# A change to a kernel

A Trainium2 kernel in Tile. Each change is traced through the code before it is run; then its result is given, and at the end why.

## The inputs

From the reference program:

~~~python
D_MODEL = 1024
BATCH = 1
SEQ = 256
DEPTH = 1
HEAD_DIM = 64
W_BR = D_MODEL // 2
N_BRANCH = 3
H_A = W_BR // HEAD_DIM
MOBA_BLOCK = 256
MOBA_TOPK = 3
MOBA_QCHUNK = 32
DIL_PAIRS = ((128, 1), (512, 4), (2048, 16))
N_DIL = len(DIL_PAIRS)
H_B = W_BR // HEAD_DIM
DIL_QCHUNK = 64
H_C = W_BR // HEAD_DIM
KV_C = 2
SWA_WINDOW = 128
N_BUCKETS = 32
REL_MAX_DIST = 2048
H_TOT = H_A + N_DIL * H_B + H_C
OFF_A = 0
OFF_B = H_A
OFF_C = H_A + N_DIL * H_B
EPS = 1e-6
NEG_INF = -1e30
SPLIT_SIZES = ([W_BR] * 4
               + [N_DIL * W_BR] * 3 + [W_BR]
               + [W_BR, KV_C * HEAD_DIM, KV_C * HEAD_DIM, W_BR]
               + [N_BRANCH * D_MODEL])
C_IN = int(sum(SPLIT_SIZES))
SPLIT_POINTS = [int(v) for v in np.cumsum(SPLIT_SIZES)[:-1]]
D_MIX = D_MODEL
ATTN_HEADS = (D_MIX // 2) // HEAD_DIM
ATTN_DIM = ATTN_HEADS * HEAD_DIM
CONV_DIM = D_MIX - ATTN_DIM
CONV_K = 3
IDX_HEADS = 8
IDX_DIM = 64
IDX_SCALE = (IDX_DIM ** -0.5) * (IDX_HEADS ** -0.5)
def setup_inputs(seed=0):
    out = dict(first_inputs(seed))
    for name, value in second_inputs(seed + 1).items():
        if name != "x":
            out[name + "_2"] = value
    return out
def setup_inputs(seed=0):
    import zlib
    import numpy as np
    out = dict(_drawn_inputs(seed))
    spreads = {}
    factors = {'ln_g': 3.984,
     'qk_g': 5.259,
     'sinks': 56.136,
     'norm1_g_2': 8.825,
     'q_norm_g_2': 64.0,
     'k_norm_g_2': 64.0,
     'kidx_norm_g_2': 48.888,
     'norm2_g_2': 8.0,
     'w_router_2': 3.931,
     'router_bias_2': 8.0,
     'w1_2': 3.971,
     'w3_2': 3.718,
     'w2_2': 3.7,
     'ws1_2': 3.541,
     'ws3_2': 3.36,
     'ws2_2': 3.353}
    for name, (base, spread) in spreads.items():
        noise = np.random.default_rng([zlib.crc32(name.encode()), seed]).standard_normal(out[name].shape)
        drawn = base * np.exp(spread * noise) if base else spread * noise
        out[name] = __import__('jax').numpy.asarray(drawn.astype(out[name].dtype))
    for name, factor in factors.items():
        out[name] = (out[name] * factor).astype(out[name].dtype)
    return out
~~~

## The kernel

This version passes the check below. Parts that the changes do not touch are left out, as marked.

~~~python
import math
from contextlib import ExitStack
import numpy as np
import concourse.bacc as bacc
import concourse.bass as bass
import concourse.tile as tile
from concourse import mybir
from concourse.bass_utils import run_bass_kernel_spmd
F32 = mybir.dt.float32
F32R = mybir.dt.float32r
I32 = mybir.dt.int32
AF = mybir.ActivationFunctionType
OP = mybir.AluOpType
AX = mybir.AxisListType
PSUM = bass.MemoryType.PSUM
DRAM = bass.MemoryType.DRAM
S = 256
D = 1024
KD = 8
NE = 64
BIG = 1e30
EPS = 1e-6
NREL = 384
QA, KA, VA, GA = 0, 512, 1024, 1536
QB, KB, VB, GB = 2048, 3584, 5120, 6656
QC, KC, VC, GC = 7168, 7680, 7808, 7936
GT = 8448
# ... lines 28 to 31 left out
    def add(name, c, idx):
        names.append((name, c))
        cols.append(idx[256 * c:256 * c + 256])
# ... lines 35 to 59 left out
ADA_EXTRA = (12, 24, 36)
POOL_PART, ROPE_CI, REL_CI, ADA_CI = 1024, 40, 2, 0
ATTN_SM, ATTN_PT, ATTN_STEP, ATTN_PV, ATTN_PACE, PTS_BUFS = 1, 2, 2, 1, (1, 1, 1), 3
STOP = False
RAW_BC, L2_KIWI, TM_K = 6, 0, (4, 6)
ADA_LAG, ADA_SKIP = 3, ()
# ... lines 66 to 102 left out
CM = {}
# ... lines 104 to 108 left out
CMW = _o
NSLOT = 2048
NB = 96
S2_BUFS = 28
SP_BUFS = 6
VEC = {}
# ... lines 115 to 120 left out
VECW = _o
def pk(w):
    n, c = w.shape
    return np.ascontiguousarray(w.reshape(n // 128, 128, c).transpose(1, 0, 2))
def cols(v):
    return v.reshape(-1, 128).T
# ... lines 127 to 144 left out
    def w13(w1, w3):
        e = w1.shape[0]
        z = np.concatenate([w1, w3], 2)
        return np.ascontiguousarray(z.reshape(e, KD, 128, 512).transpose(0, 2, 1, 3)).reshape(e, 128, -1)
    def w2p(w):
        e = w.shape[0]
        return np.ascontiguousarray(w.reshape(e, 2, 128, 1024).transpose(0, 2, 1, 3)).reshape(e, 128, -1)
# ... lines 152 to 174 left out
class Build:
    def __init__(self, tc, a, out, dbg=None):
        self.tc, self.nc, self.a, self.out, self.dbg = tc, tc.nc, a, out, dbg or {}
        self.flip = 0
        self.turn = {}
    def rot(self, pool, shape, dt, tag, bufs):
        i = self.turn.get(tag, 0)
        self.turn[tag] = (i + 1) % bufs
        return pool.tile(shape, dt, tag=f"{tag}_{i}", name=tag, bufs=1)
    def debug(self, name, t, at=None):
        if name in self.dbg:
            d = self.dbg[name] if at is None else self.dbg[name][:, at]
            self.nc.sync.dma_start(d, t)
    def copy(self, out, in_):
        self.flip ^= 1
        if self.flip:
            self.nc.scalar.activation(out, in_, AF.Copy)
        else:
            self.nc.vector.tensor_copy(out, in_)
    def behind(self, instructions):
        es = ExitStack()
        for i in instructions:
            es.enter_context(self.tc.issue_after(i))
        return es
    def fetch(self, src):
        n = src.shape[-1]
        raw = self.rot(self.wp, [128, 2048], F32, "raw", 3)[:, 0:n]
        self.last_load = self.nc.sync.dma_start(raw, src).ins
        return raw
# ... lines 204 to 217 left out
    def prime(self):
        a = self.a
        self.todo = ([a["w_in"][i] for i in range(len(L1_NAMES))] + [a["w_branch"][m] for m in range(8)]
                     + [a["w_out"][m] for m in range(4)] + [a["w_in2"][i] for i in range(len(L2_NAMES))]
                     + [a["w_out2"][m] for m in range(4)]
                     + [a["ws13"][:, 0:2048], a["ws13"][:, 2048:4096], a["ws2"]])
        self.hold = ()
        self.pool_part = POOL_PART
        self.ready = []
    def ahead(self):
        if self.todo:
            self.ready.append(self.split(self.fetch(self.todo.pop(0))))
    def weight(self):
        if len(self.ready) < 2:
            self.ahead()
        return self.ready.pop(0)
    def rsqrt(self, src, n, mul, dst, e=None):
        nc = self.nc
        e = e or nc.vector
        v = self.tiny.tile([128, 16], F32, tag="rv", name="rv")[:, 0:n]
        y = self.tiny.tile([128, 16], F32, tag="ry", name="ry")[:, 0:n]
        t = self.tiny.tile([128, 16], F32, tag="rt", name="rt")[:, 0:n]
# ... lines 240 to 254 left out
    def pst(self, shape, tag):
        t = self.rot(self.ps, [128, 512], F32, tag, 2)
        n = int(np.prod(shape[1:]))
        v = t[0:shape[0], 0:n]
        if len(shape) == 3:
            v = v.rearrange("p (a b) -> p a b", a=shape[1])
        return v
    def cm(self, n):
        lo, hi = CM[n]
        return self.cmat[:, lo:hi]
    def vec(self, n):
        lo, hi = VEC[n]
        return self.vecs[:, lo:hi]
    def small(self, shape, dt, tag, bufs=1):
        return self.mo.tile(shape, dt, tag=tag, name=tag, bufs=bufs)
    def s2(self, name, dt=F32, shape=(128, 2, S)):
        return self.s2p.tile(list(shape), dt, tag="s2", name=name)
    def wk(self, shape, tag, bufs, dt=F32):
        return self.rot(self.work, shape, dt, tag, bufs)
    def ss_add(self, ss, m):
        nc = self.nc
        sq = self.s2("sqx")
        nc.scalar.activation(sq, self.x[:, 2 * m:2 * m + 2, :], AF.Square)
        nc.vector.tensor_tensor(sq[:, 0, :], sq[:, 0, :], sq[:, 1, :], OP.add)
        for qt in range(2):
            nc.tensor.matmul(ss[:, qt, :], sq[:, 0, 128 * qt:128 * qt + 128], self.ones2, start=m == 0 and qt == 0,
                             stop=m == 3, skip_group_check=True)
    def ss_bc(self, ss):
        nc = self.nc
        r = self.tiny.tile([128, 4], F32, tag="rr", name="rr")
        self.rsqrt(ss.rearrange("p a b -> p (a b)"), 4, 1.0 / D, r)
        bc = self.pst([128, S], "O")
        for qt in range(2):
            nc.tensor.matmul(bc[:, 128 * qt:128 * qt + 128], r[:, 2 * qt:2 * qt + 1].to_broadcast([128, 128]),
                             self.vec("ident"))
        return r, bc
    def mm3(self, out, lh, ll, rh, rl, start, stop):
        nc = self.nc
        nc.tensor.matmul(out, lh, rh, start=start, stop=False)
        nc.tensor.matmul(out, lh, rl, start=False, stop=False)
        self.last_mm = nc.tensor.matmul(out, ll, rh, start=False, stop=stop).ins
    def proj_fm(self, wH, wL, xs, order=range(KD), slot=None, tag="mm"):
        ps = self.pst([128, 2, S], tag)
        for t in range(2):
            for n, k in enumerate(order):
                c = k * 256 + 128 * t
                xH, xL = xs(k)
                self.mm3(ps[:, t, :], wH[:, c:c + 128], wL[:, c:c + 128], xH, xL, n == 0, n == KD - 1)
            if slot:
                slot()
        return ps
    def proj_tm(self, wH, wL, xs, slot=None):
        ps = self.pst([128, 2, S], "mm")
        for t in range(2):
            for k in range(KD):
                c = k * 256
                xH, xL = xs(k)
                ts = slice(128 * t, 128 * t + 128)
                self.mm3(ps[:, t, :], xH[:, ts], xL[:, ts], wH[:, c:c + 256], wL[:, c:c + 256], k == 0, k == KD - 1)
            if slot:
                slot()
        return ps
    def proj_tm0(self, wH, wL, xs, slot):
        nc = self.nc
        ps = self.pst([128, 2, S], "mm")
        for part in range(2):
# ... lines 321 to 336 left out
    def head_norm(self, ps, nh, e=None):
        nc = self.nc
        sq = self.wk([128, 2 * S], "sq", 2)[:, 0:2 * nh * 64]
        nc.scalar.activation(sq.rearrange("p (t f) -> p t f", t=2), ps, AF.Square)
        ss = self.tiny.tile([128, 8], F32, tag="hss", name="hss")[:, 0:2 * nh]
        nc.vector.tensor_reduce(ss, sq.rearrange("p (h d) -> p h d", d=64), AX.X, OP.add)
        r = self.tiny.tile([128, 8], F32, tag="hr", name="hr")[:, 0:2 * nh]
        self.rsqrt(ss, 2 * nh, 1.0 / 64, r, e)
        return r
    def to_fm(self, src, nj):
        nc = self.nc
        tp = self.pst([128, nj, S], "T")
        for j in range(nj):
            for t in range(2):
                nc.tensor.transpose(tp[:, j, 128 * t:128 * t + 128], src[:, t, 128 * j:128 * j + 128],
                                    self.vec("ident"))
        return tp
    def attn_init(self):
        self.agenda = {}
        self.now = 0
        self.units = []
    def slot(self):
        for f in self.agenda.pop(self.now, []):
            f()
        if self.units:
            self.units.pop(0)()
        self.now += 1
    def drain(self):
        while self.units or self.agenda:
            self.slot()
    def later(self, d, f):
        self.agenda.setdefault(self.now + d, []).append(f)
    def attn(self, groups, load_tb, sinks, done, pace=1):
        nc = self.nc
        G = len(groups)
# ... lines 372 to 374 left out
        def qk(g):
            q, k, v = groups[g]
            if g == 0:
                for half in range(2):
                    st["m", half] = self.tiny.tile([128, 2, 4], F32, tag="am", name="am", bufs=4)
                    st["s", half] = self.tiny.tile([128, 2, 4], F32, tag="as", name="as", bufs=4)
                    st["t", half] = self.tiny.tile([128, 4], F32, tag="at", name="at", bufs=4)
# ... lines 382 to 427 left out
        def pt(g):
            for half in range(2):
                p = st["sp", half, g]
                t = self.pst([128, 384], "T")
                nc.tensor.transpose(t[:, 128:256], p[:, 0:128], self.vec("ident"))
                nc.tensor.transpose(t[:, 256:384], p[:, 128:256], self.vec("ident"))
                nc.tensor.transpose(t[:, 0:128], p[:, 256:384], self.vec("ident"))
                st["pt", half, g] = self.wk([128, 384], "pts", PTS_BUFS)
                self.copy(st["pt", half, g], t)
# ... lines 437 to 451 left out
    def run(self):
        tc, nc, a = self.tc, self.nc, self.a
        with ExitStack() as es:
            ent = es.enter_context
            self.const = ent(tc.tile_pool(name="const", bufs=1))
            self.tiny = ent(tc.tile_pool(name="tiny", bufs=3))
            self.mo = ent(tc.tile_pool(name="mo", bufs=1))
            self.wp = ent(tc.tile_pool(name="wp", bufs=3))
            self.ps = ent(tc.tile_pool(name="ps", bufs=2, space=PSUM))
            self.dram = ent(tc.tile_pool(name="dram", bufs=1, space=DRAM))
            self.vecs = self.const.tile([128, VECW], F32, tag="vecs", name="vecs")
            nc.sync.dma_start(self.vecs, a["vec"])
            self.prime()
            self.x = self.const.tile([128, KD, S], F32, tag="x", name="x")
# ... lines 466 to 471 left out
            self.cmat = self.const.tile([128, CMW], F32, tag="cmat", name="cmat")
            self.ones2 = self.const.tile([128, 2], F32, tag="ones2", name="ones2")
            nc.vector.memset(self.ones2, 1.0)
            self.hH = self.const.tile([128, KD, S], F32R, tag="hH", name="hH")
            self.hL = self.const.tile([128, KD, S], F32R, tag="hL", name="hL")
            self.ada = self.const.tile([128, 48], F32, tag="ada", name="ada")
            with ExitStack() as es1:
                ent1 = es1.enter_context
                self.work = ent1(tc.tile_pool(name="work", bufs=2))
                self.s2p = ent1(tc.tile_pool(name="s2p", bufs=S2_BUFS))
# ... lines 482 to 486 left out
            with tc.tile_pool(name="moe", bufs=1, reuse_waits="tile") as self.mp:
                self.moe()
    def xs(self, k):
        return self.hH[:, k, :], self.hL[:, k, :]
# ... lines 491 to 503 left out
        def fin():
            ps = self.pst([128, 2], "T")
            nc.tensor.matmul(ps, raw[:, 0, :], self.ones2)
            nc.vector.tensor_tensor(self.ada[:, m:m + 1], ps[:, 0:1], self.vec("b_ada")[:, m:m + 1], OP.add)
        self.later(ADA_LAG, fin)
    def layer1(self):
# ... lines 510 to 519 left out
        rext = self.dram.tile([40, NREL], F32, tag="rext", name="rext")
# ... lines 521 to 525 left out
        def raw_half(h):
            for k in range(4 * h, 4 * h + 4):
                g = self.vec("ln_g")[:, k:k + 1]
                H, L = xsH[k // 2][:, k % 2, :], xsL[k // 2][:, k % 2, :]
                nc.scalar.activation(H, x[:, k, :], AF.Copy, scale=g)
                nc.vector.scalar_tensor_tensor(L, x[:, k, :], g, H, OP.mult, OP.subtract)
            p = slice(1024 * h, 1024 * h + 1024)
            nc.scalar.activation(hi[:, p], self.raw0[:, p], AF.Copy)
            nc.vector.tensor_tensor(lo[:, p], self.raw0[:, p], hi[:, p], OP.subtract)
        def proj_raw(ps, h, wH, wL):
            for part in range(2):
                for k in range(4 * h, 4 * h + 4):
                    w = slice(256 * k, 256 * k + 256)
                    H, L = xsH[k // 2][:, k % 2, :], xsL[k // 2][:, k % 2, :]
# ... lines 540 to 581 left out
        th = self.small([128, 8], F32, "silt")
# ... lines 583 to 589 left out
        def tb_load(row, step):
            t = self.wk([128, 2, 256], "tb", 3)
            r0 = rext[row:row + 1, :]
            nc.gpsimd.dma_start(t, bass.AP(r0.tensor, r0.offset, [[1, 128], [step * NREL, 2], [1, 256]]))
            return lambda half, qt: t[:, half, 0:256] if qt == 0 else t[:, half, 128:256]
        T = {}
        br = {}
        GI = {"qa": 0, "ka": 1, "qb": 2, "kb": 3, "qc": 4}
        def qk_chunk(name, c, ps, r1=None):
# ... lines 599 to 609 left out
            def fin():
                tp = self.to_fm(qn, 2)
                gi = GI[name[:2]]
                if isq:
                    nc.scalar.activation(dst.rearrange("p j (t f) -> p (j t) f", t=2),
                                         tp.rearrange("p j (t f) -> p (j t) f", t=2)[:, :, ::-1], AF.Copy,
                                         scale=gq[:, gi:gi + 1])
                else:
                    nc.scalar.activation(dst, tp, AF.Copy, scale=self.vec("qkg")[:, gi:gi + 1])
# ... lines 619 to 628 left out
            def fin():
                tp = self.to_fm(qn, 1)
                nc.scalar.activation(kv[:, 0:1, :], tp, AF.Copy, scale=self.vec("qkg")[:, 5:6])
# ... lines 632 to 659 left out
            def f(o):
                name, c = ("ga", "gb", "gc")[i], j // 2
                if (i, c) not in br:
                    br[i, c] = (self.s2("bH", F32R), self.s2("bL", F32R))
                bH, bL = br[i, c]
                t = self.wk([128, S], "hn", 4)
                nc.vector.tensor_tensor(t.rearrange("p (q f) -> p q f", q=2),
                                        o.rearrange("p (q f) -> p q f", q=2)[:, :, ::-1],
                                        T[name, c][:, j % 2, :].rearrange("p (q f) -> p q f", q=2), OP.mult)
                nc.scalar.activation(bH[:, j % 2, :], t, AF.Copy)
                nc.vector.tensor_tensor(bL[:, j % 2, :], t, bH[:, j % 2, :], OP.subtract)
# ... lines 671 to 762 left out
        cs = self.small([128, 2, 2, 8], F32, "rp_cs")
# ... lines 764 to 801 left out
    def rope_apply(self, qn, name, nh):
        nc = self.nc
        C, Sn = (z.unsqueeze(2).to_broadcast([128, 2, nh, 16]) for z in self.rope[name])
        sw = self.tiny.tile([128, 2, 4, 16], F32, tag="rsw", name="rsw", bufs=1)[:, :, 0:nh, :]
        for half in range(2):
            o = slice(8 * half, 8 * half + 8)
            w = slice(8 - 8 * half, 16 - 8 * half)
            nc.vector.tensor_tensor(sw[:, :, :, o], qn[:, :, :, w], Sn[:, :, :, o], OP.mult)
        q16 = qn[:, :, :, 0:16]
        nc.vector.tensor_tensor(q16, q16, C, OP.mult)
        nc.vector.tensor_tensor(q16, q16, sw, OP.add)
    def raw_start(self, g, ada0):
        nc = self.nc
        st = self.raw = {"ada0": ada0}
        sc = st["sc"] = self.tiny.tile([128, 8], F32, tag="nsc", name="nsc")
        nc.vector.scalar_tensor_tensor(sc, self.ada[:, ada0 + 8:ada0 + 16], 1.0, g, OP.add, OP.mult)
        b = self.ada[:, ada0:ada0 + 8]
        b2 = st["b2"] = self.tiny.tile([128, 8, 2], F32R, tag="nb2", name="nb2", bufs=1)
        nc.vector.tensor_copy(b2[:, :, 0], b)
        nc.vector.tensor_tensor(b2[:, :, 1], b, b2[:, :, 0], OP.subtract)
        st["H"], st["L"] = [], []
    def raw_split(self, m):
# ... lines 824 to 827 left out
        H = st["H"][m]
# ... lines 829 to 835 left out
    def raw_mm(self, ps, k, wH, wL):
        nc, st = self.nc, self.raw
        H, L = st["H"][k // 2][:, k % 2, :], st["L"][k // 4][:, k % 4, :]
        nc.tensor.matmul(ps, wH, H, start=k == 0, stop=False)
        nc.tensor.matmul(ps, wL, H, start=False, stop=False)
        nc.tensor.matmul(ps[:, 0:S], wH, L, start=False, stop=k == KD - 1)
    def raw_end(self, ps, dst, tag):
        nc, st = self.nc, self.raw
        b = self.tiny.tile([128, 1], F32, tag="rb" + tag, name="rb", bufs=1)
        nc.vector.tensor_reduce(b, ps[:, S:S + 2], AX.X, OP.add)
        nc.vector.tensor_tensor(dst, ps[:, 0:S], st["bc"], OP.mult)
        return b
# ... lines 848 to 866 left out
    def layer2(self):
        tc, nc, a = self.tc, self.nc, self.a
        x = self.x
        T = {}
# ... lines 871 to 909 left out
            def fin_ki():
                tp = self.to_fm(kn.rearrange("p t u d -> p t (u d)"), 1)
                nc.scalar.activation(ki, tp[:, 0, :], AF.Copy, scale=self.rgain["kin"])
            self.later(1, fin_ki)
        mix = {}
        def mixed(k, src):
            c = k // 2
            if c not in mix:
                mix[c] = (self.s2("mH", F32R), self.s2("mL", F32R))
            H, L = mix[c][0][:, k % 2, :], mix[c][1][:, k % 2, :]
            nc.scalar.activation(H, src, AF.Copy)
            nc.vector.tensor_tensor(L, src, H, OP.subtract)
# ... lines 922 to 959 left out
                def fin():
                    nc.scalar.activation(dst, self.to_fm(qn, 2), AF.Copy, scale=gain)
# ... lines 962 to 987 left out
        def select(n):
            if n == 0:
                nc.vector.tensor_tensor(score, score, self.cm("causal"), OP.subtract)
                self.debug("score", score)
            m8 = self.tiny.tile([128, 8], F32, tag="m8", name="m8")
            for r in range(4):
                lo, hi = ((0, 256), (256, 384))[n // 2]
                nc.vector.max(m8, score[:, lo:hi])
                nc.vector.match_replace(score[:, lo:hi], m8, score[:, lo:hi], -3.0e38)
            if n == 3:
                nc.vector.tensor_scalar(mask, score, -2.0e38, BIG, OP.is_gt, OP.mult)
                nc.vector.tensor_tensor(mask, mask, self.cm("causal"), OP.max)
        def heads(j):
            c, jj = j // 2, j % 2
            vs = lambda half: slice(128 * jj + 64 * half, 128 * jj + 64 * half + 64)
            mtb = lambda half, qt: mask[:, 0:256] if qt == 0 else mask[:, 256:384]
            self.attn([(T["q", c][:, jj, :], T["k", c][:, jj, :], lambda half, t: T["v", c][:, t, vs(half)])],
                      lambda g: mtb, (None, None), lambda o: mixed(4 + j, o))
# ... lines 1006 to 1061 left out
        def token_major(qt):
            if qt == 0:
                self.tmH = self.rot(self.wp, [128, 2048], F32R, "wh", 3).rearrange("p (t d) -> p t d", t=2)
                self.tmL = self.rot(self.wp, [128, 2048], F32R, "wl", 3).rearrange("p (t d) -> p t d", t=2)
            for kk in range(2):
                tp = self.pst([128, 512], "T")
                for k in range(4):
                    nc.tensor.transpose(tp[:, 128 * k:128 * k + 128],
                                        xf[2 * kk + k // 2][:, k % 2, 128 * qt:128 * qt + 128], self.vec("ident"))
                hs = slice(512 * kk, 512 * kk + 512)
                rq = r[:, 2 * qt:2 * qt + 1]
                nc.scalar.activation(self.tmH[:, qt, hs], tp, AF.Copy, scale=rq)
                nc.vector.scalar_tensor_tensor(self.tmL[:, qt, hs], tp, rq, self.tmH[:, qt, hs], OP.mult, OP.subtract)
        ab = self.shared_a({TM_K[qt]: lambda qt=qt: token_major(qt) for qt in range(2)})
        for g in range(2):
            u = self.s2("sha")
# ... lines 1078 to 1080 left out
    def router(self, ps, lrow, r):
        nc, a = self.nc, self.a
        rt = [self.s2("r"), self.s2("r"), self.s2("r", shape=(128, 512))]
        free = [r[:, t, s:s + 128].rearrange("p (a b) -> p a b", a=2) for r in rt[:2] for t in range(2) for s in (0, 128)]
        w = lambda n: free.pop()
        lg, sa, sb, sel, G = w("r_lg"), w("r_sa"), w("r_sb"), w("r_sel"), w("r_G")
        for qt in range(2):
# ... lines 1088 to 1096 left out
        nc.vector.tensor_tensor(sa, sa, sb, OP.add)
        rb = self.vec("rb").unsqueeze(1).to_broadcast([128, 2, NE])
        nc.vector.tensor_tensor(sb, sa, rb, OP.add)
        m8 = self.tiny.tile([128, 2, 8], F32, tag="rm8", name="rm8")
# ... lines 1101 to 1110 left out
        nc.vector.tensor_copy(cnt, cps[:, 0:2])
        rk = self.pst([128, 2, NE], "O")
        nc.tensor.matmul(rk[:, 0, :], lt, sel[:, 0, :])
        nc.tensor.matmul(rk[:, 1, :], self.ones2[:, 0:1].to_broadcast([128, 128]), sel[:, 0, :], start=True, stop=False)
        nc.tensor.matmul(rk[:, 1, :], lt, sel[:, 1, :], start=False, stop=True)
        rs = w("r_rs")
        nc.vector.scalar_tensor_tensor(rs, rk, 1.0, sel, OP.add, OP.mult)
        sb_ps = self.pst([128, NE], "O")
        nc.tensor.matmul(sb_ps, cnt[:, 0:1].to_broadcast([64, 128]), lt[0:64, 0:64])
        sg = w("r_sg")
# ... lines 1121 to 1125 left out
        self.sgT = self.small([64, S], F32R, "sgT")
        nc.scalar.activation(self.sgT, gps, AF.Copy)
        nb = self.small([64, 4], F32, "nb")
        nc.vector.tensor_scalar(nb[:, 0:1], cnt[:, 0:1], 0.5, None, OP.is_gt)
# ... lines 1130 to 1139 left out
        self.slots()
        self.places = [self.place(0)]
        io = self.cm("iota")[0:64, 0:NB]
        e1, e2 = rt[2][0:64, 0:NB], rt[2][0:64, 128:128 + NB]
        nc.vector.tensor_scalar(e1, io, st[:, 0:1], nb[:, 0:1], OP.is_equal, OP.mult)
        nc.vector.tensor_scalar(e2, io, st[:, 3:4], nb[:, 1:2], OP.is_equal, OP.mult)
        p2 = self.small([64, 4], F32, "p2")
        nc.vector.tensor_copy(p2[:, 0:1], self.cm("pcol")[0:64, :])
        nc.vector.tensor_copy(p2[:, 2:3], st[:, 1:2])
        nc.vector.tensor_scalar(p2[:, 3:4], st[:, 1:2], 128.0, None, OP.add)
        lps = self.pst([1, 2, NB], "O")
        nc.tensor.matmul(lps[:, 0, :], p2[:, 0:1], e1, start=True, stop=False)
        nc.tensor.matmul(lps[:, 0, :], p2[:, 0:1], e2, start=False, stop=True)
        nc.tensor.matmul(lps[:, 1, :], p2[:, 2:3], e1, start=True, stop=False)
        nc.tensor.matmul(lps[:, 1, :], p2[:, 3:4], e2, start=False, stop=True)
        self.elist = self.small([1, 2, NB], I32, "elist")
        nc.vector.tensor_copy(self.elist, lps)
        nps = self.pst([1, 2], "O")
        nc.tensor.matmul(nps, nb[:, 2:3], self.ones2[0:64, :])
# ... lines 1159 to 1161 left out
        den = self.tiny.tile([128, 2], F32, tag="rden", name="rden")
# ... lines 1163 to 1166 left out
        self.debug("G", G.rearrange("p a b -> p (a b)"))
        self.mtH = self.small([128, 2, NE + 2], F32R, "mtH")
        self.mtL = self.small([128, 2, NE + 2], F32R, "mtL")
        nc.vector.tensor_copy(self.mtH[:, :, 0:NE], G)
        nc.vector.tensor_tensor(self.mtL[:, :, 0:NE], G, self.mtH[:, :, 0:NE], OP.subtract)
        for qt in range(2):
            nc.vector.tensor_scalar(self.mtH[:, qt, NE:NE + 2], self.cm("pcol").to_broadcast([128, 2]), 128.0 * qt,
                                    None, OP.add)
            nc.vector.tensor_scalar(self.mtL[:, qt, NE:NE + 2], self.cm("pcol").to_broadcast([128, 2]), 0.0,
                                    None, OP.mult)
        self.EB = self.small([66, NB, 2], F32, "EB")
        nc.gpsimd.memset(self.EB[64:66], 0.0)
        nc.gpsimd.memset(self.EB[64:65, :, 1:2], 1.0)
        nc.gpsimd.memset(self.EB[0:64, :, 1:2], 0.0)
        nc.vector.tensor_tensor(self.EB[0:64, :, 0], e1, e2, OP.add)
    def slots(self):
        h = [t[:, 2 * i:2 * i + 2, :].rearrange("p a b -> p (a b)") for t in (self.hH, self.hL) for i in range(4)]
        self.E, self.yH, self.yL = h[0:2], h[2:4], h[4:6]
        self.one = h[6:8]
    def place(self, c):
        nc, st, iota = self.nc, self.st, self.cm("iota")
        se = self.small([64, 2], F32, f"se{c}")
        nc.vector.tensor_scalar(se, st[:, 1:3], -512.0 * c, None, OP.add)
        one, E = self.one[c % 2][0:64], self.E[c % 2][0:66]
        nc.vector.tensor_scalar(one, iota[0:64], se[:, 0:1], None, OP.is_ge)
        nc.vector.scalar_tensor_tensor(E[0:64], iota[0:64], se[:, 1:2], one, OP.is_lt, OP.mult)
        nc.vector.tensor_scalar(E[64:66], iota[64:66], -1.0, None, OP.is_ge)
        P = (self.yH, self.yL)[c % 2]
        for t in range(2):
            R = self.pst([128, 512], "O")
            nc.tensor.matmul(R, self.sgT[:, 128 * t:128 * t + 128], E[0:64])
            self.last_place = nc.vector.scalar_tensor_tensor(P[t], R, -512.0 * c, iota, OP.add, OP.is_equal).ins
        return E, P
    def shared_a(self, between):
        w = [self.weight(), self.weight()]
        ab = [[self.pst([128, S + 2], tag) for t in range(2)] for tag in ("mm", "S")]
        for k in range(KD):
            if k in between:
# ... lines 1205 to 1210 left out
        if KD in between:
            between[KD]()
        return ab
    def shared_b(self, ab):
        nc = self.nc
        hH, hL = self.s2("shH", F32R), self.s2("shL", F32R)
        for t in range(2):
            (ua, b0), (ub, b1) = ab[0][t], ab[1][t]
            th = self.wk([128, S], "hn", 4)
            nc.scalar.activation(ua, ua, AF.Identity, bias=b0)
            nc.scalar.activation(th, ua, AF.Tanh, scale=0.5)
            nc.vector.scalar_tensor_tensor(th, th, 1.0, ua, OP.add, OP.mult)
            nc.vector.scalar_tensor_tensor(th, ub, b1, th, OP.add, OP.mult)
            nc.scalar.activation(hH[:, t, :], th, AF.Copy, scale=0.5)
            nc.vector.scalar_tensor_tensor(hL[:, t, :], th, 0.5, hH[:, t, :], OP.mult, OP.subtract)
        wH, wL = self.weight()
        for m in range(4):
            ps = self.pst([128, 2, S], ("mm", "S")[m % 2])
            for t in range(2):
                d = 2 * m + t
# ... lines 1231 to 1233 left out
            for t in range(2):
                d = 2 * m + t
                nc.vector.scalar_tensor_tensor(self.x[:, d, :], ps[:, t, :], self.ada[:, 40 + d:41 + d],
                                               self.x[:, d, :], OP.mult, OP.add)
    def moe(self):
# ... lines 1239 to 1241 left out
        def tile(shape, dt, tag, bufs=1):
            return mp.tile(shape, dt, tag=tag, name=tag, bufs=bufs)
        XT = tile([128, KD, NSLOT + 128], F32, "XT")
        ME = tile([66, NSLOT + 128], F32, "ME")
        nc.gpsimd.memset(XT[:, :, NSLOT:], 0.0)
        nc.gpsimd.memset(ME[:, NSLOT:], 0.0)
        rawt = lambda: self.rot(self.wp, [128, 2048], F32, "raw", 3)
        wht = lambda: self.rot(self.wp, [128, 2048], F32R, "wh", 3)
        wlt = lambda: self.rot(self.wp, [128, 2048], F32R, "wl", 3)
        rw = [rawt(), rawt()]
        rv = rawt()
        rw2 = [rv[:, 0:1024], rv[:, 1024:2048]]
        def load_w(h, e, p):
            c = 2048 * h + 1024 * p
            nc.sync.dma_start(rw[h][:, 1024 * p:1024 * p + 1024],
                              a["w13"][bass.ds(e, 1), :, c:c + 1024].rearrange("a p n -> p (a n)"))
        def load_v(f, e):
            nc.sync.dma_start(rw2[f], a["w2"][bass.ds(e, 1), :, 1024 * f:1024 * f + 1024]
                              .rearrange("a p n -> p (a n)"))
        e0 = nc.sync.value_load(self.elist[0:1, 0, 0:1], min_val=0, max_val=NE - 1)
        for h in range(2):
            for p in range(2):
                load_w(h, e0, p)
        dst_tags = ("S", "S", "T", "T")
        p_ins = []
        for c in range(4):
            cs = slice(512 * c, 512 * c + 512)
            E, P = self.places[c]
            if c < 3:
                self.places.append(self.place(c + 1))
            if c == 0:
                p_ins.append(self.last_place)
            for k in range(KD + 1):
                dst = self.pst([128, 512], dst_tags[k % 4])
                for t in range(2):
                    if k < KD:
                        lH, lL = self.tmH[:, t, 128 * k:128 * k + 128], self.tmL[:, t, 128 * k:128 * k + 128]
                        o = dst
                    else:
                        lH, lL, o = self.mtH[:, t, :], self.mtL[:, t, :], dst[0:66]
                    nc.tensor.matmul(o, lH, P[t], start=t == 0, stop=False)
                    nc.tensor.matmul(o, lL, P[t], start=False, stop=t == 1)
                if k == KD:
                    nc.vector.tensor_tensor(ME[:, cs], dst[0:66], E, OP.mult)
                elif k % 2:
                    nc.vector.tensor_scalar(XT[:, k, cs], dst, self.ada[:, 24 + k:25 + k], None, OP.add)
                else:
                    nc.scalar.activation(XT[:, k, cs], dst, AF.Identity, bias=self.ada[:, 24 + k:25 + k])
        WH, WL = [wht(), wht()], [wlt(), wlt()]
        VH_, VL_ = (z.rearrange("p t d -> p (t d)") for z in (self.tmH, self.tmL))
        VH = [VH_[:, 1024 * f:1024 * f + 1024] for f in range(2)]
        VL = [VL_[:, 1024 * f:1024 * f + 1024] for f in range(2)]
        xH = [tile([128, 4, 128], F32R, f"xH{h}") for h in range(2)]
        xL = [tile([128, 4, 128], F32R, f"xL{h}") for h in range(2)]
        tH = tile([128, 2, 128], F32R, "tH")
        tL = tile([128, 2, 128], F32R, "tL")
        Q = tile([128, S], F32R, "Q")
        th = tile([128, S], F32, "th")
        ht = tile([128, S], F32, "ht")
        meta = tile([128, 2], F32, "meta")
        mslice = tile([66, 128], F32, "mslice")
        acc2 = [self.pst([128, 512], t) for t in ("S", "S", "T", "T")]
        acc = [acc2[d // 2][:, S * (d % 2):S * (d % 2) + S] for d in range(KD)]
        pa = self.pst([128, 512], "mm")
        py = [self.pst([128, 512], "mm"), self.pst([128, 512], "O")]
        pm = self.pst([128, 512], "O")
        half = lambda p: slice(1024 * p, 1024 * p + 1024)
        def split_wh(h, p):
            nc.scalar.activation(WH[h][:, half(p)], rw[h][:, half(p)], AF.Copy)
        def split_wl(h, p):
            nc.vector.tensor_tensor(WL[h][:, half(p)], rw[h][:, half(p)], WH[h][:, half(p)], OP.subtract)
        def split_vh(f):
            nc.scalar.activation(VH[f], rw2[f], AF.Copy)
        def split_vl(f):
            nc.gpsimd.tensor_tensor(VL[f], rw2[f], VH[f], OP.subtract)
        def xsrc(h, s):
            return XT[:, 4 * h:4 * h + 4, bass.ds(s, 128)]
        def split_xh(h, s):
            nc.vector.tensor_scalar(xH[h], xsrc(h, s), 1.0, None, OP.mult)
        def split_xl(h, s):
            nc.vector.tensor_tensor(xL[h], xsrc(h, s), xH[h], OP.subtract)
        def stage_a(h, part):
            for k in range(4):
                ws = slice(512 * k, 512 * k + 512)
                if part == 0:
                    nc.tensor.matmul(pa, xH[h][:, k, :], WH[h][:, ws], start=h == 0 and k == 0, stop=False)
                    nc.tensor.matmul(pa, xL[h][:, k, :], WH[h][:, ws], start=False, stop=False)
                else:
                    nc.tensor.matmul(pa, xH[h][:, k, :], WL[h][:, ws], start=False, stop=h == 1 and k == 3)
        def tanh():
            nc.scalar.activation(th, pa[:, 0:256], AF.Tanh, scale=0.5)
        def hidden1():
            nc.vector.scalar_tensor_tensor(th, th, 1.0, pa[:, 0:256], OP.add, OP.mult)
        def hidden2():
            nc.vector.scalar_tensor_tensor(ht, th, meta[:, 0:1], pa[:, 256:512], OP.mult, OP.mult)
        tsrc = py[1][:, 0:256].rearrange("p (a b) -> p a b", a=2)
        def stage_t():
            for f in range(2):
                nc.tensor.transpose(py[1][:, 128 * f:128 * f + 128], ht[:, 128 * f:128 * f + 128], self.vec("ident"))
        def split_th():
            nc.scalar.activation(tH, tsrc, AF.Copy)
        def split_tl():
            nc.vector.tensor_tensor(tL, tsrc, tH, OP.subtract)
        def stage_b(h):
            hs = slice(512 * h, 512 * h + 512)
            for f in range(2):
                nc.tensor.matmul(py[h], tH[:, f, :], VH[f][:, hs], start=f == 0, stop=False)
                nc.tensor.matmul(py[h], tL[:, f, :], VH[f][:, hs], start=False, stop=False)
            for f in range(2):
                nc.tensor.matmul(py[h], tH[:, f, :], VL[f][:, hs], start=False, stop=f == 1)
        def split_yh(h):
            nc.scalar.activation(yH[h], py[h], AF.Copy)
        def split_yl(h):
            nc.vector.tensor_tensor(yL[h], py[h], yH[h], OP.subtract)
        def stage_c(h):
            for d in range(4 * h, 4 * h + 4):
                ds = slice(128 * (d % 4), 128 * (d % 4) + 128)
                nc.tensor.matmul(acc[d], yH[h][:, ds], Q, start=False, stop=False, skip_group_check=True)
                nc.tensor.matmul(acc[d], yL[h][:, ds], Q, start=False, stop=True, skip_group_check=True)
        def meta_slice(s):
            nc.vector.tensor_scalar(mslice, ME[:, bass.ds(s, 128)], 1.0, None, OP.mult)
        def meta_mm(b):
            nc.tensor.matmul(pm[:, 0:2], mslice, self.EB[:, bass.ds(b, 1), :].rearrange("p a b -> p (a b)"))
        def meta_copy():
            nc.vector.tensor_copy(meta, pm[:, 0:2])
        def make_q():
            nc.vector.tensor_scalar(Q, iota[:, 0:S], meta[:, 1:2], None, OP.is_equal)
        yH, yL, zr = self.yH, self.yL, self.one[0]
        nc.vector.tensor_scalar(zr, iota, 0.0, None, OP.mult)
        for d2 in range(4):
            nc.tensor.matmul(acc2[d2], zr[:, 0:128], zr, start=True, stop=False, skip_group_check=True)
        nc.vector.memset(ht, 0.0)
        with self.behind(p_ins):
            for p in range(2):
                split_wh(0, p)
                split_wl(0, p)
        for h in range(2):
            split_xh(h, 0)
            split_xl(h, 0)
        meta_slice(0)
        meta_mm(0)
        nc.vector.memset(meta, 0.0)
        e1 = nc.sync.value_load(self.elist[0:1, 0, 1:2], min_val=0, max_val=NE - 1)
        for p in range(2):
            load_w(0, e1, p)
            split_wh(1, p)
        n = nc.values_load(self.ecnt[0:1, 0:1], min_val=0, max_val=NB - 2)
        with tc.For_i(0, n, 1, iteration_sync="reg_based") as iv:
            with tc.manual_schedule():
                e0, e1, e2 = (nc.sync.value_load(self.elist[0:1, 0, bass.ds(iv + i, 1)], min_val=0, max_val=NE - 1)
                              for i in range(3))
                load_v(0, e0)
                make_q()
                stage_t()
                stage_a(0, 0)
                split_th()
                split_wl(1, 0)
                stage_a(0, 1)
                split_tl()
                stage_b(0)
                stage_b(1)
                split_wl(1, 1)
                s1 = nc.vector.value_load(self.elist[0:1, 1, bass.ds(iv + 1, 1)], min_val=0, max_val=NSLOT)
                meta_copy()
                split_xh(0, s1)
                stage_a(1, 0)
                split_wh(0, 1)
                split_wh(0, 0)
                split_yh(0)
                split_wl(0, 1)
                meta_slice(s1)
                split_yl(0)
                split_vh(0)
                load_v(1, e0)
                stage_a(1, 1)
                stage_c(0)
                split_vl(0)
                split_xl(0, s1)
                load_w(1, e1, 0)
                split_yh(1)
                meta_mm(iv + 1)
                split_wl(0, 0)
                split_vh(1)
                split_vl(1)
                tanh()
                split_yl(1)
                split_xh(1, s1)
                load_w(1, e1, 1)
                split_wh(1, 0)
                hidden1()
                split_wh(1, 1)
                load_w(0, e2, 1)
                hidden2()
                load_w(0, e2, 0)
                split_xl(1, s1)
                stage_c(1)
        make_q()
# ... lines 1439 to 1446 left out
        for p in range(KD // 2):
            for d in (2 * p, 2 * p + 1):
                xd, gate = self.x[:, d, :], self.ada[:, 40 + d:41 + d]
                if d not in (1, 3, 5):
                    nc.vector.scalar_tensor_tensor(xd, acc[d], gate, xd, OP.mult, OP.add)
                else:
                    o = tile([128, S], F32, "o", 2)
                    nc.scalar.activation(o, acc[d], AF.Copy, scale=gate)
                    nc.gpsimd.tensor_tensor(xd, o, xd, OP.add)
            nc.sync.dma_start(self.out[:, 2 * S * p:2 * S * p + 2 * S],
                              self.x[:, 2 * p:2 * p + 2, :].rearrange("p a b -> p (a b)"))
def build(nc, packed, dbg_shapes=None):
    aps = {k: nc.dram_tensor(k, v.shape, mybir.dt.from_np(v.dtype), kind="ExternalInput").ap()
           for k, v in packed.items()}
    out = nc.dram_tensor("out", (128, KD * S), F32, kind="ExternalOutput").ap()
    dbg = {k: nc.dram_tensor("dbg_" + k, s, F32, kind="ExternalOutput").ap() for k, s in (dbg_shapes or {}).items()}
    with tile.TileContext(nc) as tc:
        Build(tc, aps, out, dbg).run()
def kernel(**inputs):
    packed = pack_inputs(inputs)
    nc = bacc.Bacc("TRN2", target_bir_lowering=False, num_devices=1)
    build(nc, packed)
    r = run_bass_kernel_spmd(nc, [packed], core_ids=[0])
    o = np.asarray(r.results[0]["out"]).reshape(128, KD, S).transpose(2, 1, 0).reshape(1, S, D)
    return np.ascontiguousarray(o)
~~~

## The check

Each version is built for the chip and then run in the instruction-level simulator with its race detector on. The run must end, and the outputs must be finite and agree with the reference within bounds. A version can fail by a data race, a semaphore race, a deadlock, NaN or inf, wrong values, a read of memory that it has not written, or a refusal by the build. The simulator fills memory that was never written with NaN and refuses most reads of bytes that still belong to an earlier tile. Tile gives a tile its slot at its first write; tiles of one tag take their slots in the order in which the code first writes them, while other ready work may be reordered; a deadlock over slots is found when the kernel is built. The race detector takes semaphore waits and drains, with what follows from them, as order. Queue order serves between TensorE's matmuls and transposes, except in the row-tile case below; on another engine it does not order a compute instruction's write after an earlier compute instruction's read, whatever the distance. It also counts as data races, when nothing orders them, two engines on one PSUM bank and 32-partition quadrant, reads included; two matmuls from different row tiles of one tiling mode into one bank and quadrant; and two Pool instructions in which different Q7 cores both read or both write the same 16 partitions, the cores being counted from each operand's start partition. A wait on an engine's compute instruction covers its earlier compute instructions. Most reads of SBUF or PSUM bytes last written under another tensor's name are refused, padding included.

## Change 1, to the kernel above

~~~diff
--- before.py
+++ after.py
@@ -1262,35 +1262,9 @@
         for h in range(2):
             for p in range(2):
                 load_w(h, e0, p)
-        dst_tags = ("S", "S", "T", "T")
-        p_ins = []
-        for c in range(4):
-            cs = slice(512 * c, 512 * c + 512)
-            E, P = self.places[c]
-            if c < 3:
-                self.places.append(self.place(c + 1))
-            if c == 0:
-                p_ins.append(self.last_place)
-            for k in range(KD + 1):
-                dst = self.pst([128, 512], dst_tags[k % 4])
-                for t in range(2):
-                    if k < KD:
-                        lH, lL = self.tmH[:, t, 128 * k:128 * k + 128], self.tmL[:, t, 128 * k:128 * k + 128]
-                        o = dst
-                    else:
-                        lH, lL, o = self.mtH[:, t, :], self.mtL[:, t, :], dst[0:66]
-                    nc.tensor.matmul(o, lH, P[t], start=t == 0, stop=False)
-                    nc.tensor.matmul(o, lL, P[t], start=False, stop=t == 1)
-                if k == KD:
-                    nc.vector.tensor_tensor(ME[:, cs], dst[0:66], E, OP.mult)
-                elif k % 2:
-                    nc.vector.tensor_scalar(XT[:, k, cs], dst, self.ada[:, 24 + k:25 + k], None, OP.add)
-                else:
-                    nc.scalar.activation(XT[:, k, cs], dst, AF.Identity, bias=self.ada[:, 24 + k:25 + k])
         WH, WL = [wht(), wht()], [wlt(), wlt()]
-        VH_, VL_ = (z.rearrange("p t d -> p (t d)") for z in (self.tmH, self.tmL))
-        VH = [VH_[:, 1024 * f:1024 * f + 1024] for f in range(2)]
-        VL = [VL_[:, 1024 * f:1024 * f + 1024] for f in range(2)]
+        VH = [tile([128, 1024], F32R, "VH0"), self.tmH[:, 0, :]]
+        VL = [tile([128, 1024], F32R, "VL0"), self.tmL[:, 0, :]]
         xH = [tile([128, 4, 128], F32R, f"xH{h}") for h in range(2)]
         xL = [tile([128, 4, 128], F32R, f"xL{h}") for h in range(2)]
         tH = tile([128, 2, 128], F32R, "tH")
@@ -1300,11 +1274,10 @@
         ht = tile([128, S], F32, "ht")
         meta = tile([128, 2], F32, "meta")
         mslice = tile([66, 128], F32, "mslice")
-        acc2 = [self.pst([128, 512], t) for t in ("S", "S", "T", "T")]
-        acc = [acc2[d // 2][:, S * (d % 2):S * (d % 2) + S] for d in range(KD)]
         pa = self.pst([128, 512], "mm")
         py = [self.pst([128, 512], "mm"), self.pst([128, 512], "O")]
         pm = self.pst([128, 512], "O")
+        yH, yL = self.yH, self.yL
         half = lambda p: slice(1024 * p, 1024 * p + 1024)
         def split_wh(h, p):
             nc.scalar.activation(WH[h][:, half(p)], rw[h][:, half(p)], AF.Copy)
@@ -1366,27 +1339,83 @@
             nc.vector.tensor_copy(meta, pm[:, 0:2])
         def make_q():
             nc.vector.tensor_scalar(Q, iota[:, 0:S], meta[:, 1:2], None, OP.is_equal)
-        yH, yL, zr = self.yH, self.yL, self.one[0]
+        def first_block():
+            with self.behind(p_ins):
+                for h in range(2):
+                    for p in range(2):
+                        split_wh(h, p)
+                        split_wl(h, p)
+                for h in range(2):
+                    split_xh(h, 0)
+                    split_xl(h, 0)
+            load_v(0, e0)
+            load_v(1, e0)
+            for h in range(2):
+                for p in range(2):
+                    load_w(h, e1, p)
+            meta_slice(0)
+            meta_mm(0)
+            meta_copy()
+        def first_hidden():
+            for h in range(2):
+                for part in range(2):
+                    stage_a(h, part)
+            tanh()
+            hidden1()
+            hidden2()
+            split_vh(0)
+            split_vl(0)
+        def second_block():
+            for p in range(2):
+                split_wh(0, p)
+                split_wl(0, p)
+            for p in range(2):
+                split_wh(1, p)
+                load_w(0, e2, p)
+            for h in range(2):
+                split_xh(h, s1)
+                split_xl(h, s1)
+            meta_slice(s1)
+            meta_mm(1)
+        e1, e2 = (nc.sync.value_load(self.elist[0:1, 0, i:i + 1], min_val=0, max_val=NE - 1) for i in (1, 2))
+        s1 = nc.vector.value_load(self.elist[0:1, 1, 1:2], min_val=0, max_val=384)
+        dst_tags = ("S", "S", "T", "T")
+        p_ins = []
+        for c in range(4):
+            cs = slice(512 * c, 512 * c + 512)
+            E, P = self.places[c]
+            if c < 3:
+                self.places.append(self.place(c + 1))
+            if c == 0:
+                p_ins.append(self.last_place)
+            for k in range(KD + 1):
+                dst = self.pst([128, 512], dst_tags[k % 4])
+                for t in range(2):
+                    if k < KD:
+                        lH, lL = self.tmH[:, t, 128 * k:128 * k + 128], self.tmL[:, t, 128 * k:128 * k + 128]
+                        o = dst
+                    else:
+                        lH, lL, o = self.mtH[:, t, :], self.mtL[:, t, :], dst[0:66]
+                    nc.tensor.matmul(o, lH, P[t], start=t == 0, stop=False)
+                    nc.tensor.matmul(o, lL, P[t], start=False, stop=t == 1)
+                if k == KD:
+                    nc.vector.tensor_tensor(ME[:, cs], dst[0:66], E, OP.mult)
+                elif k % 2:
+                    nc.vector.tensor_scalar(XT[:, k, cs], dst, self.ada[:, 24 + k:25 + k], None, OP.add)
+                else:
+                    nc.scalar.activation(XT[:, k, cs], dst, AF.Identity, bias=self.ada[:, 24 + k:25 + k])
+            if c < 3:
+                (first_block, first_hidden, second_block)[c]()
+        acc2 = [self.pst([128, 512], t) for t in ("S", "S", "T", "T")]
+        acc = [acc2[d // 2][:, S * (d % 2):S * (d % 2) + S] for d in range(KD)]
+        split_vh(1)
+        nc.vector.tensor_tensor(VL[1], rw2[1], VH[1], OP.subtract)
+        zr = self.one[0]
         nc.vector.tensor_scalar(zr, iota, 0.0, None, OP.mult)
         for d2 in range(4):
             nc.tensor.matmul(acc2[d2], zr[:, 0:128], zr, start=True, stop=False, skip_group_check=True)
-        nc.vector.memset(ht, 0.0)
-        with self.behind(p_ins):
-            for p in range(2):
-                split_wh(0, p)
-                split_wl(0, p)
-        for h in range(2):
-            split_xh(h, 0)
-            split_xl(h, 0)
-        meta_slice(0)
-        meta_mm(0)
-        nc.vector.memset(meta, 0.0)
-        e1 = nc.sync.value_load(self.elist[0:1, 0, 1:2], min_val=0, max_val=NE - 1)
-        for p in range(2):
-            load_w(0, e1, p)
-            split_wh(1, p)
         n = nc.values_load(self.ecnt[0:1, 0:1], min_val=0, max_val=NB - 2)
-        with tc.For_i(0, n, 1, iteration_sync="reg_based") as iv:
+        with tc.For_i(1, n, 1, iteration_sync="reg_based") as iv:
             with tc.manual_schedule():
                 e0, e1, e2 = (nc.sync.value_load(self.elist[0:1, 0, bass.ds(iv + i, 1)], min_val=0, max_val=NE - 1)
                               for i in range(3))
@@ -1450,7 +1479,7 @@
                 if d not in (1, 3, 5):
                     nc.vector.scalar_tensor_tensor(xd, acc[d], gate, xd, OP.mult, OP.add)
                 else:
-                    o = tile([128, S], F32, "o", 2)
+                    o = (th, ht)[p % 2]
                     nc.scalar.activation(o, acc[d], AF.Copy, scale=gate)
                     nc.gpsimd.tensor_tensor(xd, o, xd, OP.add)
             nc.sync.dma_start(self.out[:, 2 * S * p:2 * S * p + 2 * S],
~~~

### Trace

1. Hunks in order.
- Hunk 1a removes the gather loop (`dst` on PSUM tags S, T; writes `XT`, `ME`) from the head of `moe`.
- Hunk 1b makes `VH[0]`, `VL[0]` new `mp` tiles `[128, 1024]` F32R, and `VH[1]`, `VL[1]` views of `tmH[:, 0, :]`, `tmL[:, 0, :]`.
- Hunk 2 moves `acc2`/`acc` later and binds `yH, yL` earlier.
- Hunk 3 adds `first_block`, `first_hidden`, `second_block`, loads `e1`, `e2`, `s1` (max 384), and re-inserts the gather loop with one block after chunks 0, 1, 2. It then splits `V[1]`, drops the memsets of `ht` and `meta`, and starts `For_i` at 1.
- Hunk 4 makes the epilogue's `o` alternate between `th` and `ht`.

2. SBUF space. New: 2 × 1024 × 4 = 8192 bytes per partition. Removed: `o`, 2 × 256 × 4 = 2048 bytes. Net growth 6144 bytes. `XT` is 8 × 2176 × 4 = 69632 and `ME` 8704; the `wp` pool holds 9 × 8192 = 73728. `VECW`, `CMW` and the `tiny` and `mo` totals are left out, so the total cannot be formed. The risk stays open.

3. PSUM slots. `rot` gives each tag two names with `bufs=1`: mm_0, mm_1, S_0, S_1, T_0, T_1, O_0, O_1, eight banks. `py[1]` and `pm` come from two successive `self.pst(..., "O")` calls, so they take both O names. Call `py[1]`'s name O_a and `pm`'s name O_b. `rot` stores `(i + 1) % bufs`, so the next "O" call yields O_a again.

4. In the passing order all `place` calls precede these two calls. Now `place(c + 1)` runs after them, with `R = self.pst([128, 512], "O")` for t = 0, 1. Every `place` therefore takes R0 on O_a and R1 on O_b. Does an R compete with a live `pm`?

5. The trips, following O_b in the order the code first writes it:
- c = 0: `place(1)` writes R1 on O_b, read by `scalar_tensor_tensor(P[t], R, ...)`, then free. After the gather, `first_block` calls `meta_mm(0)`: `nc.tensor.matmul(pm[:, 0:2], mslice, ...)`. This is `pm`'s first write, and it takes O_b.
- c = 1: `if c < 3: self.places.append(self.place(c + 1))` runs `place(2)`. Its t = 1 trip writes a new R on O_b, a first write that follows `pm`'s in code order.
- `pm` is released only after all of its accessors, among them `meta_mm(1)` in `second_block` (after c = 2), and `meta_copy`, `meta_mm(iv + 1)` in the loop.

6. Can those accessors finish before R1 of `place(2)` is written? R1 feeds `P[1]` of `places[2]`. At c = 2, `nc.tensor.matmul(o, lH, P[t], ...)` reads it, and the result fills `XT[:, k, 1024:1536]` and `ME`. The loop reads `XT[:, ..., bass.ds(s, 128)]` and `ME[:, bass.ds(s, 128)]` with `max_val=NSLOT`, a range that includes columns 1024 to 1535. The loop's `meta_mm(iv + 1)` reads `mslice` from `meta_slice(s1)` on that `ME`, and writes `pm`. The chain is: release of `pm` ← loop's `meta_mm` ← `ME` chunk 2 ← `P[1]` ← R1 ← slot O_b ← release of `pm`. This is a cycle over a one-slot tag, and `place(3)` at c = 2 repeats it.

7. Does O_a offer a way out? `py[1]` is first written by `stage_t` in the loop, after every R0, so O_a is sound. The tag of R1 is fixed by the Python counter at trace time, so R1 cannot move to O_a. The parity of `self.turn["O"]` on entry to `moe` only decides whether O_b is O_0 or O_1; each `place` covers both names, so `pm` collides either way. The cycle holds on every schedule.

8. Other PSUM tags. `pa` is first written in `first_hidden` on an mm name, and no later "mm" call appears in the printed part of `moe` apart from `py[0]` on the other name. `acc2` is created and first written after the last `dst`, as before. These close.

9. Aliasing of `yH`/`yL` with `P`. `P = (self.yH, self.yL)[c % 2]`. The three new blocks do not call `split_yh` or `split_yl`, so they do not overwrite `P` during the gather. `zr = self.one[0]` is written after c = 3, and its earlier use in `place(2)` is a tracked write-after-read.

10. `V` for block 0. `load_v(0, e0)`, `load_v(1, e0)` write both halves of `rv`. `split_vh(0)` writes the new `VH0`, leaving `tmH` intact for chunks 2 and 3. `split_vh(1)` writes `tmH[:, 0, :]` after c = 3 has read it. In the loop's first trip `load_v(0, e0)` overwrites `rw2[0]` after `split_vl(0)` read it. All four V operands are written before the first `stage_b`.

11. Pipeline state at iv = 1. The loop top expects `ht`, `meta` and `V` for block iv − 1 = 0. `hidden2` writes `ht`, `meta_copy` writes `meta`, so the dropped memsets leave nothing unwritten. It expects x, `WH[0]`, `WL[0]`, `WH[1]`, `rw[1]` and `pm` for block 1: `second_block` writes them from `e1` and `s1`, and `split_wl(1, p)` follows in the loop. `rw[0]` must hold expert iv + 1 = 2, and `load_w(0, e2, p)` comes after `split_wl(0, p)`. The indices agree.

12. The range of `s1`. 384 + 128 = 512 lies inside chunk 0, written at c = 0. With S = 256 tokens an expert holds at most 256 slots, and block 1 would start at 128 or at the first expert's count. The lines that form `st` are left out (router), so the bound is not confirmed.

13. The `wh`/`wl` rotation. `WH`, `WL` are now first written during the gather while `tmH`, `tmL` are live. Three names per tag serve three tiles provided the turn has not come back to `tmH`'s name; `split` and the order of the calls in `layer2` are left out. Any clash would be a further slot cycle, since `tmH` was already live through the loop as `VH`.

14. Epilogue. p = 0, 1, 2 with d = 1, 3, 5 use `th`, `ht`, `th`, each `[128, 256]` F32 in SBUF, legal for the GpSimd add. Reuse of `th` at p = 2 is a tracked write-after-read.

15. Weighing. The slot cycle on O_b between `pm` and R1 of `place(2)` follows from printed lines and holds on every schedule; a deadlock over slots is found when the kernel is built. The 6144 bytes of SBUF growth could give a refusal for space, but that is possible only and cannot be summed. No simulator fault can come earlier than the build. The forecast is a deadlock reported by the build.

Verdict before the run: it deadlocks (chance of passing: 3 in 100).

### Result

The version deadlocked.

~~~text
DeadlockException: Deadlock detected!
Tile O_7723 (needed by I-7724, InstMatmult from kernel.py::1197) is waiting for a slot of tag 'O_1' of pool 'ps' (bufs=1); all of that tag's slots are held by O_7601.
Tile S_7844 (needed by I-7845, InstMatmult from kernel.py::1399) is waiting for a slot of tag 'S_0' of pool 'ps' (bufs=1); all of that tag's slots are held by S_7820.
Tile S_7850 (needed by I-7851, InstMatmult from kernel.py::1399) is waiting for a slot of tag 'S_1' of pool 'ps' (bufs=1); all of that tag's slots are held by S_7826.
Tile T_7856 (needed by I-7857, InstMatmult from kernel.py::1399) is waiting for a slot of tag 'T_1' of pool 'ps' (bufs=1); all of that tag's slots are held by T_7832.
Tile T_7862 (needed by I-7863, InstMatmult from kernel.py::1399) is waiting for a slot of tag 'T_0' of pool 'ps' (bufs=1); all of that tag's slots are held by T_7838.
If the tiles on a line above must be live at the same time, raise bufs= for their tag or give some of them another tag.
  line 1497, in kernel: build(nc, packed)
  line 1492, in build: with tile.TileContext(nc) as tc:
~~~

## Trying a fix

Steps 4 to 6 found this: `O_7601` is `pm`, holding `O_1`, and `O_7723` is `place(2)`'s second `R`, written at line 1197. The S and T lines only follow: `acc2` at line 1399 waits behind the last `dst` tiles. `pm` must sit on a name the gather never rotates.

~~~diff
--- before.py
+++ after.py
@@ -1276,6 +1276,6 @@
         mslice = tile([66, 128], F32, "mslice")
         pa = self.pst([128, 512], "mm")
-        py = [self.pst([128, 512], "mm"), self.pst([128, 512], "O")]
-        pm = self.pst([128, 512], "O")
+        pm = self.pst([128, 512], "mm")
+        py = [self.pst([128, 512], "O"), self.pst([128, 512], "O")]
         yH, yL = self.yH, self.yL
         half = lambda p: slice(1024 * p, 1024 * p + 1024)
~~~

During the gather `pa` and `pm` hold the two mm names, `dst` the four S and T names, and `R` alone uses the O names. Both `py` tiles are first written in the loop, after every `R` is read, so the cycle is gone with eight banks still. The loop starting at 1 was hidden by the deadlock and remains the main risk; the pipeline state at `iv = 1` agrees on paper. Chance of passing: 80 in 100.

The patched version passed the check.

The run passed, so the deadlock is gone and no second fault shows; the patched version was not run on a chip. The patch cures the fault and gives up neither overlap nor any part of the change. Line 1399 is not `acc2` but the gather's `nc.tensor.matmul(o, lH, P[t], ...)`: chunk 2's fifth to eighth `dst` wait behind its first four. "must sit" is too strong: a short-lived `pm` for block 0 would also do.

## Why change 1 failed

A tile gets its slot at its first write and is released after its last accessor, so on a one-slot name a tile must not outlive the first write of a later tile that its own last accessor depends on. `rot` makes such names with `bufs=1`. In the earlier kernel every `place` preceded `pm`'s first write, so each `R` was already free when `pm` took the slot.

On a chip. The build stops while the instructions are being ordered, so no program exists and nothing reaches a chip.

The trace in hindsight. Steps 5 and 6 decided it, and they hold. Step 11 names the wrong writer for one buffer: `rw[1]` for block 1 is filled by `load_w(h, e1, p)` in `first_block`, and `second_block` only reads it in `split_wh(1, p)`. The contents at `iv = 1` are as the step says. Steps 2, 12 and 13 rested on left-out lines (space totals, `router`, `split`). The patched version keeps the 6144 bytes of SBUF growth, `max_val=384` for `s1` and the `wh`/`wl` rotation unchanged, so space and rotation raise no fault at build, and the bound of 384 is settled only for the simulated inputs.

To carry over. When work is moved earlier into a loop that takes tiles from a rotating one-slot tag, list the first writes on each name in code order and check that no tile is first written before a later tile of the same name that one of its own accessors depends on.
